# A change to a kernel

A Trainium2 kernel in raw Bass. Each change is traced through the code before it is run; then its result is given, and at the end why.

## The inputs

From the reference program:

~~~python
D_MODEL = 1024
BATCH = 1
SEQ = 256
DEPTH = 2
GRID_W = 64
HEAD_DIM = 128
ATTN_WIDTH = D_MODEL
N_HEADS = ATTN_WIDTH // HEAD_DIM
N_KV_HEADS = 2
GROUP = N_HEADS // N_KV_HEADS
KV_WIDTH = N_KV_HEADS * HEAD_DIM
Q_BLOCK = 128
ROPE_THETA = 10000.0
ROPE_HALF = HEAD_DIM // 2
POOL_WINDOWS = (2, 4, 8, 16)
N_POOL_GROUPS = 4
POOL_WIDTH = D_MODEL // 2
POOL_GROUP_DIM = POOL_WIDTH // N_POOL_GROUPS
IN_COLS = ATTN_WIDTH + 2 * KV_WIDTH + POOL_WIDTH + 2 * D_MODEL
N_PEER_HEADS = 8
PEER_QUERY_DIM = 512
SUBKEY_DIM = PEER_QUERY_DIM // 2
N_KEYS = 128
N_EXPERTS = N_KEYS * N_KEYS
PEER_TOPK = 16
TOKEN_BLOCK = 128
N_ADA = 6
EPS = 1e-6
DEPTH_2 = 4
N_MIXERS = 3
HEAD_DIM_2 = 64
ROT_DIM = HEAD_DIM_2 // 4
ROPE_THETA_2 = 500000.0
NORM_EPS = 1e-6
D_FF = 4 * D_MODEL
DIFF_HEADS = D_MODEL // (2 * HEAD_DIM_2)
DIFF_QK_WIDTH = DIFF_HEADS * 2 * HEAD_DIM_2
DIFF_V_DIM = 2 * HEAD_DIM_2
DIFF_IN = 2 * DIFF_QK_WIDTH + DIFF_HEADS * DIFF_V_DIM
DENSE_Q_BLOCK = 128
MOBA_TOPK = 3
def setup_inputs(seed=0):
    out = dict(first_inputs(seed))
    for name, value in second_inputs(seed + 1).items():
        if name != "x":
            out[name + "_2"] = value
    return out
def setup_inputs(seed=0):
    import zlib
    import numpy as np
    out = dict(_drawn_inputs(seed))
    spreads = {}
    factors = {'q_norm_w': 8.0,
     'k_norm_w': 8.0,
     'pool_scale': 2.972,
     'mlp_norm_g_2': 3.204,
     'diff_lam_q2_2': 4.059,
     'diff_subln_g_2': 3.852,
     'swa_b_in_2': 25.668,
     'swa_sinks_2': 18.377,
     'final_norm_g_2': 7.86}
    for name, (base, spread) in spreads.items():
        noise = np.random.default_rng([zlib.crc32(name.encode()), seed]).standard_normal(out[name].shape)
        drawn = base * np.exp(spread * noise) if base else spread * noise
        out[name] = __import__('jax').numpy.asarray(drawn.astype(out[name].dtype))
    for name, factor in factors.items():
        out[name] = (out[name] * factor).astype(out[name].dtype)
    return out
~~~

## The kernel

This version passes the check below. Parts that the changes do not touch are left out, as marked.

~~~python
from contextlib import ExitStack
import concourse.bass as bass
import numpy as np
from concourse import mybir
F32 = mybir.dt.float32
F32R = mybir.dt.float32r
I32 = mybir.dt.int32
U32 = mybir.dt.uint32
ALU = mybir.AluOpType
ACT = mybir.ActivationFunctionType
AX = mybir.AxisListType.X
P = 128
# ... lines 13 to 26 left out
PH = 8
NKEY = 128
NEXP = NKEY * NKEY
TOPK = 16
GB = 8
NSET = 4
SETROWS = TOPK // NSET
VLAG = 2
LANDED = 16 * PH * NT * TOPK // GB
VLANDED = 16 * SETROWS * PH * NT
# ... lines 37 to 146 left out
CHUNKS = [(0, 0), (1, 0), (0, 1), (1, 1)] + [(h, t) for h in range(2, PH) for t in range(NT)]
NCH = len(CHUNKS)
ROWS_TAKEN = [1 + sum(CHUNKS[i][1] != CHUNKS[i - 1][1] for i in range(1, c + 1)) for c in range(NCH)]
# ... lines 150 to 166 left out
def program(nc, T, out):
    with ExitStack() as ctx:
# ... lines 169 to 189 left out
        vbuf = sb("vbuf", [P, GB, D])
# ... lines 191 to 208 left out
        vals = sb("vals", [P, 2, TOPK])
        idxu = sb("idxu", [P, 2, TOPK], U32)
        idxf = sb("idxf", [P, 2, TOPK])
        posu = sb("posu", [P, 3, TOPK], U32)
        posfl = sb("posfl", [P, 4, TOPK])
        base_f = sb("base_f", [P, 1])
        tops = sb("tops", [P, 4, TOPK])
        nmx = sb("nmx", [P, 4, 1])
        smax = sb("score_max", [P, 2, NT])
        eidx = sb("eidx", [P, 4, TOPK], U32)
        hdot = sb("hdot", [P, 4, TOPK])
        gel = sb("gel", [P, 4, TOPK])
        eg = sb("eg", [P, 4, TOPK])
        ers = sb("ers", [P, 4, 2])
        actw = sb("actw", [P, 4, TOPK])
# ... lines 224 to 238 left out
        wst = rowb[:, 0, :].rearrange("p (b g c) -> p b g c", b=2, g=TOPK)
# ... lines 240 to 244 left out
        eidxT = small[:, 3 * P:3 * P + 4 * TOPK].bitcast(U32).rearrange("p (b n) -> p b n", b=4)
# ... lines 246 to 277 left out
        def idx_at(cb):
            return psS[:, 0, 32 * (cb % 2):32 * (cb % 2) + TOPK]
# ... lines 280 to 379 left out
        u_ld = [sem(f"u_rows_landed{i}") for i in range(GB)]
        v_ld = [sem(f"v_set_landed{i}") for i in range(NSET)]
# ... lines 382 to 443 left out
        def _(sp):
# ... lines 445 to 480 left out
            for l in range(DEPTH):
# ... lines 482 to 555 left out
                sp.wait_ge(v_free, NSET * 2 * PH)
# ... lines 557 to 565 left out
                for s in range(NSET):
                    sp.wait_ge(v_ld[s], (l + 1) * VLANDED)
# ... lines 568 to 620 left out
        def _(pe):
# ... lines 622 to 780 left out
            for l in range(DEPTH):
# ... lines 782 to 920 left out
                def weights_by_pair(c):
                    pe.wait_ge(rw_ready, c + 1)
                    if c + 1 < NCH:
                        pe.wait_ge(it_used, c + 2)
                    pe.matmul(w_at(c), rep_w, cst("g16"), start=True, stop=True, skip_group_check=True).then_inc(wt_done, 1)
                def expert_sum(c):
                    t = CHUNKS[c][1]
                    last = c >= NCH - NT
                    pe.wait_ge(wst_ready, c + 1)
                    for s in range(NSET):
                        if s == 2 and 0 < c < NCH - 2:
                            indices_by_pair(c + 2)
                        if c == NCH - 1 and s == NSET - 1:
                            pe.sem_inc(arrive, 1)
                        pe.wait_ge(v_ld[s], l * VLANDED + 64 * (c + 1))
                        for half in range(2):
                            for b in range(4):
                                mm = pe.matmul(lin[32 * b:32 * b + 32, 2 * half + t, :], wst[:, c % 2, 4 * b + s, :],
                                               vrow(SETROWS * s + b)[:, half * 512:(half + 1) * 512], start=False, stop=last and s == NSET - 1,
                                               skip_group_check=True)
                        if c < NCH - 1:
                            mm.then_inc(v_free, 1)
                        elif s == NSET - 1:
# ... lines 944 to 1060 left out
                for c in range(1, NCH):
# ... lines 1062 to 1233 left out
        def _(act):
# ... lines 1235 to 1296 left out
            for l in range(DEPTH):
# ... lines 1298 to 1395 left out
                for c in range(1, NCH):
                    hidden_gelu(c)
                    if c + 1 < NCH:
# ... lines 1399 to 1552 left out
        def _(dve):
# ... lines 1554 to 1821 left out
            for l in range(DEPTH):
# ... lines 1823 to 2006 left out
                def topk_part(c, part):
# ... lines 2008 to 2021 left out
                    grid = [P, TOPK, TOPK]
# ... lines 2023 to 2026 left out
                    def m(q):
                        return sc2[:, 4 + q, :].rearrange("p (a b) -> p a b", a=TOPK)
# ... lines 2029 to 2050 left out
                    dve.tensor_tensor(rep_i[:, cb % 2, :].rearrange("p (a k) -> p a k", k=TOPK),
                                      along8(posfl[:, 1, :]), m8[:, :].rearrange("p (a k) -> p a k", k=TOPK),
                                      ALU.mult).then_inc(ri_ready, 1)
                def along8(a):
                    return a.rearrange("p (a k) -> p a k", a=1).to_broadcast([P, 8, TOPK])
# ... lines 2056 to 2058 left out
                def dots(c, after=None):
                    if after is None:
                        after = {4 * step + 3: [lambda step=step: topk_part(c + 2, step)] for step in range(4)} if c + 2 < NCH else {}
                    cb = c % 4
                    dve.wait_ge(xr_ready, ROWS_TAKEN[c])
                    for k in range(TOPK):
                        n = 16 * c + k
                        dve.wait_ge(u_ld[n % GB], l * LANDED + (32 * c + 16 * (k // GB + 1)))
                        dve.tensor_tensor_reduce(ubuf[:, n % GB, :], ubuf[:, n % GB, :], x_row, 1.0, 0.0,
                                                 ALU.mult, ALU.add, hdot[:, cb, k:k + 1]).then_inc(h_ready, 1)
                        if k < TOPK - 1:
# ... lines 2070 to 2077 left out
                    dve.tensor_tensor(rep_w.rearrange("p (a k) -> p a k", k=TOPK), along8(actw[:, cb, :]),
                                      m8[:, :].rearrange("p (a k) -> p a k", k=TOPK), ALU.mult).then_inc(rw_ready, 1)
                    if c + 1 < NCH:
                        take_indices(c + 1)
                    for do in after.get(TOPK - 1, []):
# ... lines 2083 to 2124 left out
                for c in range(3, NCH):
# ... lines 2126 to 2151 left out
                for t in range(NT):
                    if t == 0:
                        dve.wait_ge(v_free, NSET * 2 * PH)
# ... lines 2155 to 2287 left out
                    if n == 7:
                        swa_columns(C, m, 4)
                    if n in (8, 9):
                        rope2(12, 4, range(n - 8, n - 7))
                    if n == 9:
                        dve.sem_inc(qk_ready, 1)
                    if n == 11:
                        swa_columns(C, m, 6)
                attention(C, m, None, beside)
                dve.wait_ge(pv_used, C.out)
                gains = None if m is not DIFF else pcol[:, 64 + 8 * slot:72 + 8 * slot]
                halves = [lin[:, 2, :], lin[:, 3, :]]
                if m is DIFF:
                    head_squares(m.nout - 1)
                    half_stats(4)
                    xT_low(C, gains, 0, 4, halves)
                    half_scale(4, 2 * slot + 2)
                    dve.sem_inc(tok_ready, 1)
                else:
                    dve.sem_inc(tok_ready, 1)
                    xT_low(C, gains, 0, 4, halves)
                xT_low(C, gains, 4, KC)
                dve.wait_ge(lo_ready, q0 + NPC)
                low(C)
                u = C.unit
                residual_half(C, 0, (pc_used, NPC * (u - 1)))
                low_with_xT(C, pcol[:, 32 + 8 * i:40 + 8 * i], lambda: residual_half(C, 1, (pc_used, NPC * u)), 3, "block")
                row_stats(C)
                ub = i * 8
                def square(n, b):
                    wait_loop(dve, rl_done, n + (ub + 1))
                    dve.tensor_tensor(rl(b), rl(b), rl(b), ALU.mult).then_inc(sq_done, 1)
                def act_low(n, b):
                    wait_loop(dve, ahi_done, n + (ub + 1))
                    dve.tensor_tensor(a_s[:, b, 1, :], rl(b), a_s[:, b, 0, :].bitcast(F32), ALU.subtract).then_inc(a_done, 1)
                q = NPC * (C.unit - 1)
                low(C, "block")
                square(0, 0)
                act_low(0, 0)
                s2 = C.next_slot()
                s3 = C.next_slot()
                with dve.Fori(0, 3) as r:
                    for b in range(2):
                        n = 2 * r + (b + 1)
                        q0 = 16 * r + (q + (2 + 2 * b) * NPC)
                        low_at(s2[0], q0, "flat", D)
                        square(n, 1 - b)
                        low_at(s3[0], q0 + NPC, "block", D)
                        act_low(n, 1 - b)
                for _ in range(10):
                    C.next_slot()
                low(C)
                square(7, 1)
                q0 = NPC * C.unit
                s7, _ = C.next_slot()
                low_at(s7, q0, "flat", D, range(0, 2))
                act_low(7, 1)
                low_at(s7, q0, "flat", D, range(2, NPC))
                residual_half(C, 0, (lin_done, i + 1), st[:, 2:4])
            residual_half(C, 1, (pc_used, NPC * C.unit), st[:, 2:4])
            row_stats(C)
            dve.wait_ge(n_rstd, DEPTH2 + 2)
            for t in range(NT):
                link(dve.scalar_tensor_tensor(out=xn[:, t, :], in0=x[:, t, :], scalar=st[:, 4 + t:5 + t], in1=rowb[:, 1, :],
                                              op0=ALU.mult, op1=ALU.mult))
            dve.sem_inc(xn_ready, 2)
        @block.gpsimd
        def _(pool):
            table = {"u": T["expert_u"].rearrange("l e d -> (l e) d"), "v": T["expert_v"].rearrange("l e d -> (l e) d")}
            for l in range(DEPTH):
                for n in range(8):
                    slot = UNIT_AT["in", n][0] if n else 0
                    pool.wait_ge(hi_ready, NPC * n + NPC)
                    pool.tensor_tensor(part(3, 1, "flat", D), raw_unit(slot)[:, 3 * D:4 * D], part(3, 0, "flat", D).bitcast(F32),
                                       ALU.subtract).then_inc(lo3_ready, 1)
                def u_rows(c, g):
                    n = 16 * c + 4 * g
                    if g == 0:
                        pool.wait_ge(idx_ready, c + 1)
                    if n >= GB:
# ... lines 2368 to 2373 stand in the diff
                            in_offset=bass.IndirectOffsetOnAxis(ap=eidx[:, c % 4, k:k + 1], axis=0),
                        ).then_inc(u_ld[(16 * c + k) % GB], 16)
                def v_rows(q):
                    c, s = q // NSET, q % NSET
# ... lines 2378 to 2383 stand in the diff
                            out=vrow(SETROWS * s + b), out_offset=None, in_=table["v"],
                            in_offset=bass.IndirectOffsetOnAxis(ap=eidxT[:, c % 4, g:g + 1], axis=0),
                        ).then_inc(v_ld[s], 16)
                for c in range(NT * PH):
                    for g in range(4):
                        u_rows(c, g)
                        if 4 * c + g >= VLAG:
                            v_rows(4 * c + g - VLAG)
                for q in range(NSET * NT * PH - VLAG, NSET * NT * PH):
                    v_rows(q)
                layer_end(pool, l)
            C = Counts(RING2)
            C.slot[0] = -1
            for m in MIXERS2:
                for _ in range(4 if m is SWA else 6):
                    C.next_slot()
                q0 = NPC * C.unit
                o_slot, _ = C.next_slot()
                for p in range(NPC):
                    pool.wait_ge(hi_ready, q0 + p + 1)
                    pool.tensor_tensor(part(p, 1, "flat", D), raw_piece(o_slot, p, "flat", D), part(p, 0, "flat", D).bitcast(F32),
                                       ALU.subtract).then_inc(lo_ready, 1)
                for _ in range(17):
                    C.next_slot()
def kernel(**inputs):
    import concourse.bacc as _bacc
    from concourse.bass_utils import run_bass_kernel_spmd as _run
    nc = _bacc.Bacc("TRN2", target_bir_lowering=False, num_devices=1)
    arrays, tensors = {}, {}
    for name in INS1 + INS2:
        a = np.ascontiguousarray(inputs[name])
        arrays[f"in_{name}"] = a
        tensors[name] = nc.dram_tensor(f"in_{name}", a.shape, mybir.dt.from_np(a.dtype), kind="ExternalInput").ap()
    arrays["in_consts"] = const_table()
    tensors["consts"] = nc.dram_tensor("in_consts", (P, CW), F32, kind="ExternalInput").ap()
    out = nc.dram_tensor("out_0", (1, S, D), F32, kind="ExternalOutput").ap()
    program(nc, tensors, out)
    r = _run(nc, [arrays], core_ids=[0])
    return r.results[0]["out_0"]
~~~

## The check

Each version is built for the chip and then run in the instruction-level simulator with its race detector on. The run must end, and the outputs must be finite and agree with the reference within bounds. A version can fail by a data race, a semaphore race, a deadlock, NaN or inf, wrong values, a read of memory that it has not written, or a refusal by the build. The simulator fills memory that was never written with NaN and refuses most reads of bytes that still belong to an earlier tile.

## Change 1, to the kernel above

~~~diff
--- before.py
+++ after.py
@@ -2368,6 +2368,9 @@
                         pool.wait_ge(h_ready, n - GB + 4)
                     else:
                         pool.wait_ge(u_free, n + 4)
+                    q = n // 4 - 1 - VLAG
+                    if q >= 0:
+                        pool.wait_ge(v_ld[q % NSET], l * VLANDED + 64 * (q // NSET) + 32)
                     for k in range(4 * g, 4 * g + 4):
                         pool.indirect_dma_start(
                             out=ubuf[:, (16 * c + k) % GB, :], out_offset=None, in_=table["u"],
@@ -2378,6 +2381,9 @@
                     if s == 0:
                         pool.wait_ge(it_used, c + 1)
                     pool.wait_ge(v_free, q + 1)
+                    n = 4 * (q + VLAG) + 1
+                    if n < TOPK * NCH:
+                        pool.wait_ge(u_ld[n % GB], l * LANDED + 16 * (n // GB + 1))
                     for b in range(SETROWS):
                         g = 4 * b + s
                         pool.indirect_dma_start(
~~~

### Trace

1. The diff, hunk by hunk.
 - Hunk 1, in `u_rows(c, g)`, after the `h_ready`/`u_free` wait: Pool gains a wait on `v_ld[q % NSET]` with `q = n // 4 - 1 - VLAG`, threshold `l * VLANDED + 64 * (q // NSET) + 32`.
 - Hunk 2, in `v_rows(q)`, after the `v_free` wait: Pool gains a wait on `u_ld[n % GB]` with `n = 4 * (q + VLAG) + 1`, threshold `l * LANDED + 16 * (n // GB + 1)`, guarded by `n < TOPK * NCH`.
 - No buffer, shape, index, DMA or increment changes. Both waits sit on the issuing engine, which is a legal place.

2. Constants. `CHUNKS` has 4 + 6·NT entries and `NT * PH` is the chunk count. With S = 256 and 128 partitions NT is 2, so NCH = 16. LANDED = 16·8·2·16/8 = 512 and VLANDED = 16·4·8·2 = 1024. Each u slot takes 32 rows a layer (32·16 = 512). Each v set takes 16 visits of 4 rows (16·64 = 1024). The layer bases agree with the increments.

3. Does either wait block on something Pool has yet to issue? Let j = 4c + g. The loop runs `u_rows` for j, then `v_rows(j - 2)`.
 - j = 0, 1, 2: q in hunk 1 is -3, -2, -1, so no wait.
 - j = 3: q = 0, set 0, threshold 32. `v_rows(0)` was issued at j = 2.
 - j = 30: q = 27, set 3, threshold 64·6 + 32 = 416. `v_rows(27)` was issued at j = 29.
 - j = 63: q = 60, set 0, threshold 64·15 + 32 = 992. `v_rows(60)` was issued at j = 62.
 With l = 1, j = 3 waits for 1056, above the 1024 left by layer 0. Every target is already issued and needs no further Pool work, so no cycle arises here.

4. Hunk 2 by the same count. At q = 0, n = 9: slot 1, threshold 32, and rows 8 to 11 were issued just before in `u_rows` at j = 2. At q = 27, n = 117: slot 5, threshold 16·15 = 240, issued at j = 29. At q = 61, n = 253: slot 5, threshold 512, the last row of that slot but still issued at j = 63. At q = 62, n = 257 and the guard skips it. No deadlock.

5. Is the u threshold met by one set of increments only? `u_ld` has one semaphore per slot, and each row adds 16 once. The next row on that slot waits for `h_ready`, raised by a `dots` reduction that waited for the earlier row. At most one DMA per slot is in flight, so 32 for n = 9 can only mean row 1 and row 9 both landed. The formula equals the one in `dots`: `32 * c + 16 * (k // GB + 1)`. This wait is exact.

6. Is the v threshold equally exact? One call of `v_rows(q)` issues `for b in range(SETROWS)`, four DMAs, all with `.then_inc(v_ld[s], 16)` and no printed wait between them. The semaphore goes from 64·(q//4) to 64·(q//4) + 64 while four DMAs are in flight together. The new wait asks for +32. Take q = 0: the value 32 can come from rows 0 and 1, from rows 2 and 3, or from partial counts of all four.

7. Does the Pool queue order them? The Trainium skill's DMA page states that two DMAs through the same engine are not ordered in completion, and that nothing orders DMAs across the 16 engines. It also says that with DMAs in flight sharing one semaphore, another's early completions can fill the count. So which increments meet the wait is undetermined.

8. The older waits on `v_ld` differ: PE uses `64 * (c + 1)` and SP uses `(l + 1) * VLANDED`, both the full total of a visit. The next visit to the set needs `v_free`, raised after PE saw that total, so those are unambiguous. The new threshold is the only printed one that stops inside a group.

9. Does any data depend on the half count? The u DMAs after it write `ubuf`, guarded by `h_ready`, and `vbuf` readers keep their full waits. Values would therefore stay right; the fault lies in the semaphore alone.

10. Weighing. No deadlock, data race or value fault follows. The +32 wait on `v_ld` can be met by different increments on every visit from j = 3 on, which a race detector should report as a semaphore race. The remaining doubt is whether the simulator treats same-queue completions as ordered, in which case the version would pass as harmless pacing.

Verdict before the run: it fails with a semaphore race (chance of passing: 25 in 100).

### Result

The version failed with a semaphore race.

~~~text
SemaphoreRace: Pool (I-19515) waits for semaphore $183 v_set_landed0 >= 32, which can be met by Pool (I-19502) (incremented it to 16), Pool (I-19505) (incremented it to 32) and also by Pool (I-19508) (incremented it to 48), Pool (I-19511) (incremented it to 64): on hardware the wait may pass after either.
~~~

## Trying a fix

Step 6 found it: the message's 32 on `v_set_landed0` is the new wait's `+ 32` at q = 0, while the four rows of `v_rows(0)` bring the semaphore from 0 to 64 unordered. Only the visit's full 64 names a definite set of increments.

~~~diff
--- before.py
+++ after.py
@@ -2371,5 +2371,5 @@
                     q = n // 4 - 1 - VLAG
                     if q >= 0:
-                        pool.wait_ge(v_ld[q % NSET], l * VLANDED + 64 * (q // NSET) + 32)
+                        pool.wait_ge(v_ld[q % NSET], l * VLANDED + 64 * (q // NSET) + 64)
                     for k in range(4 * g, 4 * g + 4):
                         pool.indirect_dma_start(
~~~

At 64 the wait counts all four rows of visit q, issued one step earlier, and the next visit to that set is issued by Pool only after this wait. No target depends on later Pool work, so no deadlock appears. The `u_ld` wait counts one row per slot at its exact total. The remaining risk is a fault in left-out lines that the first message hid, which looks small. Chance of passing: 95 in 100.

The patched version passed the check.

The run confirms that a threshold of 64 removes the reported race and that no second fault stood behind it in the check; the patched version was not run on a chip. The patch cures the fault and keeps both added waits. It gives up the half-visit pacing: rows of a visit that could still be in flight at `+ 32` must now land before the next u rows are issued.

## Why change 1 failed

When a wait counts increments of DMAs, an increment that it does not count is harmless only when it is ordered after the wait, or after the increments that the wait counts. The wait for 32 counts two of the four rows of `v_rows(0)`. The other two were issued before the wait, and nothing orders their increments after the counted ones, which is what the message reports. The Trainium skill's DMA page supports this: DMAs through one engine are not ordered in completion. Before the change the printed `v_ld` waits used full totals, `64 * (c + 1)` and `(l + 1) * VLANDED`.

On a chip the wait may pass with different rows landed, but in the printed code no data relies on that half count, so only the checker objects.

The trace in hindsight. The forecast was right. Step 6 decided it, with step 7 supplying the completion rule, and step 8 rightly set the full totals apart. The result settles the doubt left in step 10 for this wait: the checker does not treat the increments of these four DMAs of one Pool queue as ordered. The second added wait, on `u_ld` in `v_rows`, stays in the patched version, which passed with it, in line with steps 4 and 5. Step 9's view that values would stay right with the half count has no run of its own: not run.

To carry over. When a wait is added on a semaphore that several unordered DMAs raise, check that its threshold is the total after all those that can be in flight at the wait. A smaller count is safe only where every increment it leaves out is ordered after the wait or after the increments it counts.
